# A change to a kernel

A Trainium2 kernel in Tile. Each change is traced through the code before it is run; then its result is given, and at the end why.

## The inputs

From the reference program:

~~~python
D_MODEL = 1024
BATCH = 1
SEQ = 512
DEPTH = 2
HEAD_DIM = 64
N_MEM_HEADS = 4
MEM_WIDTH = N_MEM_HEADS * HEAD_DIM
SEQ_WIDTH = D_MODEL - MEM_WIDTH
N_MEM = 256
ROPE_THETA = 10000.0
DSA_HEADS = SEQ_WIDTH // HEAD_DIM
IDX_HEADS = 8
IDX_DIM = 64
DSA_MAX_TOPK = 256
SPARSE_Q_BLOCK = 32
GLA_HEADS = 4
GLA_DV = SEQ_WIDTH // GLA_HEADS
GLA_DK = GLA_DV // 2
GLA_GATE_RANK = 16
GLA_TAU = 16.0
GLA_CHUNK = 64
N_GROUPS = 4
EXPERTS_PER_GROUP = 8
EXPERT_TOPK = 2
EXPERT_FF = 256
ALPHA = (2 * DEPTH) ** 0.25
BETA = (8 * DEPTH) ** -0.25
LN_EPS = 1e-5
RMS_EPS = 1e-6
N_DSA_LAYERS = (DEPTH + 1) // 2
N_GLA_LAYERS = DEPTH // 2
DSA_SPLITS = [SEQ_WIDTH, SEQ_WIDTH, SEQ_WIDTH, IDX_HEADS * IDX_DIM, IDX_DIM, IDX_HEADS, MEM_WIDTH]
GLA_SPLITS = [GLA_HEADS * GLA_DK, GLA_HEADS * GLA_DK, SEQ_WIDTH, SEQ_WIDTH, GLA_GATE_RANK, MEM_WIDTH]
DSA_IN_WIDTH = sum(DSA_SPLITS)
GLA_IN_WIDTH = sum(GLA_SPLITS)
kernel_name = "hybrid_dsa_gla_memory_hmoe_deepnorm"
~~~

The reference program's inputs, by name, type and shape:

~~~text
x: float32 [1, 512, 1024]
mem: float32 [1, 256, 1024]
positions: int32 [1, 512]
dsa_w_in: float32 [1, 1024, 3144]
dsa_idx_k_g: float32 [1, 64]
dsa_idx_k_b: float32 [1, 64]
gla_w_in: float32 [1, 1024, 2576]
gla_w_gate: float32 [1, 16, 384]
gla_b_gate: float32 [1, 384]
gla_norm_g: float32 [1, 192]
w_mem_kv: float32 [2, 1024, 512]
w_out: float32 [2, 1024, 1024]
ln1_g: float32 [2, 1024]
ln1_b: float32 [2, 1024]
ln2_g: float32 [2, 1024]
ln2_b: float32 [2, 1024]
moe_w_group: float32 [2, 1024, 4]
moe_b_group: float32 [2, 4]
moe_w_router: float32 [2, 4, 1024, 8]
moe_b_router: float32 [2, 4, 8]
moe_w13: float32 [2, 4, 8, 1024, 512]
moe_w2: float32 [2, 4, 8, 256, 1024]
~~~

## The kernel

This version passes the check below. Parts that the changes do not touch are left out, as marked.

~~~python
import itertools
import math
from contextlib import ExitStack, contextmanager, nullcontext
import numpy as np
import concourse.bass as bass
import concourse.tile as tile
from concourse import mybir
from concourse._compat import with_exitstack
F32 = mybir.dt.float32
F32R = mybir.dt.float32r
BF16 = mybir.dt.bfloat16
I32 = mybir.dt.int32
# ... lines 13 to 16 left out
S = 512
NT = S // P
D = 1024
KD = D // P
# ... lines 21 to 28 left out
NE = 32
FF = 256
CAP = 64
QE = 4
# ... lines 33 to 105 left out
class Block:
# ... lines 107 to 118 left out
    def free(self):
        self.arena.put(self)
class Arena:
# ... lines 122 to 131 left out
    def get(self, n, low=False):
# ... lines 133 to 135 left out
        for lo, hi in zip(edge[::2], edge[1::2]):
            for i in sorted({*range(lo, hi - u + 1, u), *range(hi - u, lo - 1, -u)}):
# ... lines 138 to 140 left out
        if best is None:
            raise MemoryError(f"{n} of {self.room()} free")
# ... lines 143 to 162 left out
class Ring:
    def __init__(self, arena, n, count):
        self.blocks = arena.many(count, n)
    def next(self):
        self.blocks.append(self.blocks.pop(0))
        return self.blocks[-1]
    def free(self, n=None):
        for _ in range(n or len(self.blocks)):
            self.blocks.pop(0).free()
# ... lines 172 to 196 left out
class Trunk:
# ... lines 198 to 207 left out
        self.ar = Arena(self.nc, ARENA)
# ... lines 209 to 242 left out
    def split(self, raw, hi, lo, eng=None):
        self.nc.scalar.activation(hi, raw, AF.Copy)
        (eng or self.nc.vector).tensor_sub(lo, raw, hi.bitcast(F32))
    def split_piece(self, view, n, q, kp=2, to=None):
        if not to and self.place in INPL:
# ... lines 248 to 250 left out
        hi, lo = to or (self.ar.get(kp * n), self.ar.get(kp * n))
        self.split(raw.v(kp * n), hi.v(kp * n, dt=F32R), lo.v(kp * n, dt=F32R))
        raw.free()
        return hi, lo, n, kp
    def split_later(self, view, n, q, kp):
        raw = self.ar.get(kp * n)
        self.nc.sync.dma_start(raw.v(kp, n), view[:, kp * q:kp * (q + 1), :])
        def rest():
            hi = self.ar.get(kp * n)
            self.split(raw.v(kp * n), hi.v(kp * n, dt=F32R), raw.v(kp * n, dt=F32R))
            return hi, raw, n, kp
# ... lines 262 to 264 left out
    def piece(self, pieces, k, c0=0, c1=None):
        hi, lo, n, kp = pieces[k // pieces[0][3]]
        at = (k % kp) * n + c0
        w = (n if c1 is None else c1) - c0
        return hi.v(w, dt=F32R, at=at), lo.v(w, dt=F32R, at=at)
    def free_pieces(self, pieces):
        for hi, lo, _, _ in pieces:
            hi.free()
            lo.free()
# ... lines 274 to 288 left out
        nc.vector.tensor_copy(self.before_b, self.c("before"))
# ... lines 290 to 306 left out
    def rope_tables(self):
# ... lines 308 to 344 left out
        tmp.free()
# ... lines 346 to 415 left out
    def attend_start(self):
        self.pr, self.pt = Ring(self.ar, 512, 3), Ring(self.ar, 512, 4)
    def attend_end(self):
        self.pr.free()
        self.pt.free()
# ... lines 421 to 511 left out
    def clear(self, Y, quarter):
# ... lines 513 to 516 left out
        zb.free()
    def dsa_layer(self, Y):
        nc, tc, ar = self.nc, self.tc, self.ar
# ... lines 520 to 544 left out
        qms, kds = Ring(ar, 256, 4), Ring(ar, P, 4)
# ... lines 546 to 574 left out
        for b in (kgb, qms, kds):
            b.free()
# ... lines 577 to 600 left out
        memory = self.mem_attention(qmT, kmT, vm, mix)
# ... lines 602 to 610 left out
        for half in range(2):
# ... lines 612 to 614 left out
            if half:
                run(choice)
                run(memory)
                for b in (self.rope_b, qiT_b, kiT_b, acc_b, qmT_b, kv_b):
                    b.free()
# ... lines 620 to 637 left out
        for b in (qT_b, kT_b, v_b, bias_b):
            b.free()
# ... lines 640 to 655 left out
    def post_mixer(self, layer, mix, xsrc, mixer):
        nc, ar, wk = self.nc, self.ar, self.wk
# ... lines 658 to 660 left out
        xb = ar.many(NT, D)
        for i in range(NT):
            nc.sync.dma_start(xb[i].v(D), xsrc[:, i, :])
        N = 256
        st = wk.tile([P, NT, D // N, 6], F32, name="lst", bufs=1)
        def project(c, i, w):
# ... lines 667 to 669 left out
            xa = xb[i].v(N, at=c * N)
            nc.vector.scalar_tensor_tensor(xa, xa, ALPHA, ps[:, :N], op0=OP.mult, op1=OP.add)
            nc.vector.bn_stats(st[:, i, c, :], xa)
        def norm(i):
            x = xb[i].v(D)
# ... lines 675 to 681 left out
        def turn(i):
            x = xb[i].v(D)
# ... lines 684 to 690 left out
        def logits(i):
            x, xT = xb[i].v(D), xTs[i]
# ... lines 693 to 696 left out
            self.copy_act(hi[i], x)
            nc.gpsimd.tensor_sub(lo[i], x, hi[i].bitcast(F32))
# ... lines 699 to 727 left out
        for c in range(done, NC):
# ... lines 729 to 739 left out
            hb, hi, lo = [], [], [b.v(D, dt=F32R) for b in xb]
            self.prefetch(layer)
            with self.in_order():
                for i in range(NT + 3):
                    if i < NT:
                        project(c, i, w)
                        norm(i)
                        for b in mix.tiles[i]:
                            b.free()
                        hb.append(ar.get(D))
                        hi.append(hb[i].v(D, dt=F32R))
# ... lines 751 to 759 left out
        for h, l in mix.cols.values():
            h.free()
            l.free()
        return xb, hb, hi, lo
# ... lines 764 to 915 left out
    def expert_hidden(self, xe, e4, w13):
        nc, wk = self.nc, self.wk
        h = self.mm([P, 512])
        for k in range(KD):
            w = w13(k)
            for c in range(2):
                nc.tensor.matmul(h[c * CAP:(c + 1) * CAP, 0:256], xe[k][:, e4 * CAP:(e4 + 1) * CAP],
                                 w[:, c * 256:(c + 1) * 256], start=(k == 0), stop=(k == KD - 1))
        sa = wk.tile([P, P], F32, name="sa")
        nc.scalar.activation(sa, h[:, 0:P], AF.Silu)
        nc.vector.tensor_mul(sa, sa, h[:, P:2 * P])
        t = self.transposes([sa])
        aT = wk.tile([P, P], F32, name="aT", bufs=3)
        nc.vector.tensor_copy(aT, t[:, 0, :])
        return aT
    def gather(self, q, hi, lo, meanwhile=()):
        nc, wk = self.nc, self.wk
        W = QE * CAP
        oh = wk.tile([P, NT, W], F32R, name="oh", bufs=1)
        for i, n in ((0, 2), (2, 1), (3, 1)) if not q else ((0, 2), (2, 2)):
            ins = nc.vector.tensor_tensor(oh[:, i:i + n].rearrange("p i (e c) -> p i e c", e=QE),
                                          self.c("iota")[:, None, None, 0:CAP].to_broadcast([P, n, QE, CAP]),
                                          self.slm[:, i:i + n, q * QE:(q + 1) * QE, None].to_broadcast([P, n, QE, CAP]),
                                          OP.is_equal)
        if meanwhile:
            with self.tc.issue_after(ins.ins):
                for f in meanwhile:
                    f()
        xe = [v[:, k] for v in (self.xe.next().v(KD // 2, W) for _ in range(2)) for k in range(KD // 2)]
        def products(k, tiles=range(NT)):
            for i in tiles:
                for part in (hi, lo):
                    nc.tensor.matmul(pss[k // 2][:, k % 2, :], part[i][:, k * P:(k + 1) * P], oh[:, i, :],
                                     start=(i == 0 and part is hi), stop=(i == NT - 1 and part is lo))
        pss = {}
        for k2 in range(KD // 2):
            if k2 not in pss:
                pss[k2] = self.mm([P, 2, W])
            ps = pss[k2]
            if q or k2 > 1:
                products(2 * k2)
                products(2 * k2 + 1)
            elif k2 == 0:
                pss[1] = self.mm([P, 2, W])
                for tiles in (range(NT - 1), (NT - 1,)):
                    products(0, tiles)
                    products(2, tiles)
                products(1)
                products(3)
            for kk in range(2):
                k = 2 * k2 + kk
                g, b = self.gT[:, 0, k:k + 1], self.gT[:, 1, k:k + 1]
                if kk:
                    nc.scalar.activation(xe[k], ps[:, kk, :], AF.Identity, bias=b, scale=g)
                else:
                    nc.vector.tensor_scalar(xe[k], ps[:, kk, :], g, b, op0=OP.mult, op1=OP.add)
        pi = self.pv([P, QE // 2, 2, 3])
        for j in range(QE // 2):
            e = q * QE + 2 * j
            for i in range(NT):
                nc.tensor.matmul(pi[:, j], oh[:, i, 2 * j * CAP:2 * (j + 1) * CAP], self.V[:, i, e:e + 2, :],
                                 start=(i == 0), stop=(i == NT - 1))
        val = self.sm.tile([P, QE // 2, 3], F32, name="val")
        for s in range(2):
            nc.vector.tensor_copy(val[s * CAP:(s + 1) * CAP], pi[s * CAP:(s + 1) * CAP, :, s, :])
        wt = self.sm.tile([P, QE // 2], F32, name="wts")
        nc.vector.tensor_add(wt, val[:, :, 1], val[:, :, 2])
        tmp = self.sm.tile([P, QE // 2], F32, name="slt")
        if q < NE // QE - UNG:
            nc.vector.tensor_scalar(tmp, val[:, :, 0], 0.5, 8192.0, op0=OP.is_lt, op1=OP.mult)
            idx = self.sm.tile([P, QE // 2], I32, name="idx")
            nc.vector.scalar_tensor_tensor(idx, val[:, :, 0], -1.0, tmp, op0=OP.add, op1=OP.add)
            return xe, wt, idx
        nc.vector.tensor_scalar(tmp, val[:, :, 0], S + 0.5, -float(S), op0=OP.is_gt, op1=OP.mult)
        nc.vector.tensor_add(tmp, tmp, val[:, :, 0])
        return xe, wt, tmp
    def moe(self, layer, hi, lo, hb, xb, Y, done):
        nc, wk, ar = self.nc, self.wk, self.ar
        NQ = NE // QE
        scat = []
        got, spread = self.gather(0, hi, lo, (self.routing_rows,)), []
        for q in range(NQ):
# ... lines 998 to 1011 stand in the diff
                    self.residual(layer, hb, xb)
                last = q == NQ - 1 and j == QE // 2 - 1
                fill = self.read_back(Y, hb) if last else None
                with self.in_order() if last and FPIN else nullcontext():
                    for s in range(2):
                        e4 = 2 * j + s
                        w = self.loaded.pop((layer, q * QE + e4))
                        aTs.append(self.expert_hidden(xe, e4, w[1].__getitem__))
                        ws.append(w)
                        for blk in w[0][0]:
                            blk.free()
                        if last and FILL == 0:
                            fill(2 * s)
                            fill(2 * s + 1)
# ... lines 1026 to 1031 stand in the diff
                if local:
                    yb = (ar.get(D), ar.get(D))
                    yh, yl = (b.v(D, dt=F32R) for b in yb)
                else:
                    ys = wk.tile([P, D], F32, name="ys", tag="ys")
                for c in range(2):
                    y = self.pv([P, 512])
                    for f in range(2):
                        for s in range(2):
                            nc.tensor.matmul(y[s * CAP:(s + 1) * CAP, :], aTs[s][:, f * CAP:(f + 1) * CAP],
                                             ws[s][2][2 * f + c], start=(f == 0), stop=(f == 1))
                    cs = slice(c * 512, (c + 1) * 512)
                    if local:
                        nc.scalar.activation(yh[:, cs], y, AF.Copy, scale=wt[:, j:j + 1])
                        nc.vector.scalar_tensor_tensor(yl[:, cs], y, wt[:, j:j + 1], yh[:, cs].bitcast(F32),
                                                       op0=OP.mult, op1=OP.subtract)
                    else:
                        nc.scalar.activation(ys[:, cs], y, AF.Copy, scale=wt[:, j:j + 1])
                for w in ws:
                    for blk in w[0][1]:
                        blk.free()
                if local:
                    ohb = ar.get(S)
                    oh = ohb.v(S, dt=F32R)
                    nc.vector.tensor_scalar(oh, self.c("iota"), idx[:, j:j + 1], None, op0=OP.is_equal)
                    spread.append((oh, yh, yl, (ohb, *yb)))
                    if q == NQ - 2 and j == 0:
                        continue
                    self.combine(layer, hb, spread, done if last else None)
                    for _, _, _, bs in spread:
                        for b in bs:
                            b.free()
                    spread = []
                    continue
                if (q, j) == OVF_AT:
                    self.overflow(layer, hi, lo, Y)
                st = nc.gpsimd.indirect_dma_start(
                    out=Y, out_offset=bass.IndirectOffsetOnAxis(ap=idx[:, j:j + 1], axis=0),
                    in_=ys, in_offset=None, bounds_check=2 * S - 1, oob_is_err=False)
                for s in scat:
                    self.tc.declare_no_dep(st.ins, s.ins, reason="rows of other slots")
                scat.append(st)
    def overflow(self, layer, hi, lo, Y):
        nc, tc, wk = self.nc, self.tc, self.wk
        bs = self.ar.many(2, 512)
        ob = self.ar.get(2048)
        count = nc.values_load(self.novf[0:1, 0:1], min_val=0, max_val=MAXBLK - 1)
        with tc.For_i(0, count, 1) as n:
            e = nc.values_load(self.ovf_e[0:1, bass.ds(n, 1)], engines=[mybir.EngineType.SP], min_val=0, max_val=NE - 1)
            pm = wk.tile([P, 3, NT], F32, name="opm", bufs=1)
            off = wk.tile([P, 1], F32, name="oof", bufs=1)
            nc.sync.dma_start(pm.rearrange("p a i -> p (a i)"), self.ovf_pm[bass.ds(e, 1)].rearrange("o p i -> p (o i)"))
            nc.sync.dma_start(off, self.ovf_off[0:1, bass.ds(n, 1)].to_broadcast([P, 1]))
            w13, w2 = (lambda k, src=src: self.load_rows(src, k, bs[k % 2])[0] for src in self.expert_rows(layer, e))
            nc.vector.tensor_scalar(pm[:, 0, :], pm[:, 0, :], off, None, op0=OP.subtract)
            oh = ob.v(NT, CAP)
            for i in range(NT):
                nc.vector.tensor_scalar(oh[:, i, :], self.c("iota")[:, 0:CAP], pm[:, 0, i:i + 1], None, op0=OP.is_equal)
            xe = [ob.v(CAP, at=256 + k * CAP) for k in range(KD)]
            ps = self.mm([P, KD, CAP])
            for k in range(KD):
                for i in range(NT):
                    for part in (hi, lo):
                        nc.tensor.matmul(ps[:, k, :], part[i].bitcast(F32)[:, k * P:(k + 1) * P], oh[:, i, :],
                                         start=(i == 0 and part is hi), stop=(i == NT - 1 and part is lo))
            for k in range(KD):
                nc.vector.tensor_scalar(xe[k], ps[:, k, :], self.gT[:, 0, k:k + 1], self.gT[:, 1, k:k + 1],
                                        op0=OP.mult, op1=OP.add)
            pi = self.pv([P, 512])
            for i in range(NT):
                nc.tensor.matmul(pi[:CAP, 0:2], oh[:, i, :], pm[:, 1:3, i], start=(i == 0), stop=(i == NT - 1))
            val = wk.tile([CAP, 2], F32, name="oval", bufs=1)
            nc.vector.tensor_copy(val, pi[:CAP, 0:2])
            big = wk.tile([CAP, 1], F32, name="obig", bufs=1)
            nc.vector.tensor_scalar(big, val[:, 0:1], 0.5, 8192.0, op0=OP.is_lt, op1=OP.mult)
            idx = wk.tile([CAP, 1], I32, name="oidx", bufs=1)
            nc.vector.scalar_tensor_tensor(idx, val[:, 0:1], -1.0, big, op0=OP.add, op1=OP.add)
            ys = wk.tile([P, D], F32, name="ys", tag="ys")
            aT = self.expert_hidden(xe, 0, w13)
            for c in range(2):
# ... lines 1112 to 1119 left out
        for blk in (*bs, ob):
            blk.free()
    def residual(self, layer, hb, xb):
        nc, ar = self.nc, self.ar
        gb = ar.get(D), ar.get(D)
        g, b = gb[0].v(D), gb[1].v(D)
        self.spread_norm("ln1_g", g)
        self.spread_norm("ln1_b", b)
        nc.gpsimd.tensor_scalar(b, b, ALPHA, None, op0=OP.mult)
        for i in range(NT):
            x = hb[i].v(D)
            nc.vector.tensor_add(x, hb[i].v(D, dt=F32R).bitcast(F32), xb[i].v(D, dt=F32R).bitcast(F32))
            nc.vector.scalar_tensor_tensor(x, x, ALPHA, g, op0=OP.mult, op1=OP.mult)
            nc.gpsimd.tensor_add(x, x, b)
        for blk in (*gb, *xb):
            blk.free()
    def read_back(self, Y, hb):
        nc, ar = self.nc, self.ar
# ... lines 1138 to 1141 left out
        def add(i):
            x, y = hb[i].v(D), yb[i].v(2, D)
# ... lines 1144 to 1151 left out
            if not YPE[i]:
                yb[i].free()
        self.yb = yb
        return add
    def combine(self, layer, hb, spread, done):
        nc, ar, sm = self.nc, self.ar, self.sm
        if done:
# ... lines 1159 to 1162 left out
            self.rows.free()
            sqb = ar.get(D)
        st = {}
        def add(i):
            x = hb[i].v(D)
# ... lines 1168 to 1179 left out
            if pe:
                self.yb[i].free()
# ... lines 1182 to 1243 left out
        for blk in (*hb, gb, sqb):
            blk.free()
    def gla_x(self):
        nc = self.nc
        xT = [(self.ar.get(4 * S), self.ar.get(4 * S), S, 4) for _ in range(2)]
        def fill(i, x2):
            for h in range(2):
                t = self.transposes([x2[:, (4 * h + j) * P:(4 * h + j + 1) * P] for j in range(4)])
                hi, lo = (b.v(4, S, dt=F32R)[:, :, i * P:(i + 1) * P] for b in xT[h][:2])
                self.copy_act(hi, t)
                nc.vector.tensor_sub(lo, t, hi.bitcast(F32))
        return xT, fill
    def gla_layer(self, x, kv, Y):
        nc, ar, wk = self.nc, self.ar, self.wk
# ... lines 1258 to 1294 left out
        az_b.free()
        a1T_b.free()
# ... lines 1297 to 1309 left out
        memory = self.mem_attention(qmT, kmT, vm, mix)
# ... lines 1311 to 1314 left out
        qmT_b.free()
        kv_b.free()
# ... lines 1317 to 1321 left out
        gt_b.free()
# ... lines 1323 to 1359 left out
        for b in (kT_b, qT_b, bT_b):
            b.free()
# ... lines 1362 to 1384 left out
        kl_b.free()
# ... lines 1386 to 1390 left out
    def gla_out(self, mix, atT, v, qb, st, sr, blocks):
# ... lines 1392 to 1430 left out
        for b in blocks:
            b.free()
    def gla_intra(self, kT, qT, bT, atT):
        nc, ar = self.nc, self.ar
        nc.gpsimd.memset(atT, 0.0)
        ad_b = ar.get(GH * NT * 32)
        ad = ad_b.v(GH * NT, 32)
        nc.gpsimd.memset(ad, 0.0)
        sizes = (64, 32, 16, 8, 4, 2, 1, 0)
        room = [ar.get(GH * S) for _ in range(IBUF)]
        def factors(li, B):
            f_b = room[li % IBUF]
            f = f_b.v(GH, S, parts=GDK)
            halves = lambda t: t.rearrange("p h (n u b) -> p (h n) u b", u=2, b=B)
            bv, fv, kv, qv = (halves(t) for t in (bT, f, kT, qT))
            n = GH * S // (2 * B)
            ref = bv[:, :, 0, B - 1:B].to_broadcast([GDK, n, B])
            nc.vector.tensor_sub(fv[:, :, 0, :], ref, bv[:, :, 0, :])
            nc.vector.tensor_sub(fv[:, :, 1, :], bv[:, :, 1, :], ref)
            nc.scalar.activation(f, f, AF.Exp)
            nc.gpsimd.tensor_mul(fv[:, :, 0, :], fv[:, :, 0, :], kv[:, :, 0, :])
            nc.vector.tensor_mul(fv[:, :, 1, :], fv[:, :, 1, :], qv[:, :, 1, :])
            return f
        def products(li, B, kk, qq):
            if B == 64:
                pps = [self.sc([64, 2, NT, 64]) for _ in range(2)]
                for h in range(GH):
                    for i in range(NT):
                        nc.tensor.matmul(pps[h // 2][:, h % 2, i, :], kk[:, h, i * P:i * P + 64],
                                         qq[:, h, i * P + 64:(i + 1) * P], start=True, stop=True)
                for a, pp in enumerate(pps):
                    nc.vector.tensor_copy(atT[0:64, 2 * a:2 * a + 2, :, 64:128], pp)
            elif B == 32:
                ps = self.sc([P, GH, NT, 32])
                for h in range(GH):
                    for i in range(NT):
                        for c in (0, 2):
                            o = i * P + c * 32
                            nc.tensor.matmul(ps[c * 32:(c + 1) * 32, h, i, :], kk[:, h, o:o + 32],
                                             qq[:, h, o + 32:o + 64], start=True, stop=True)
                for c in (0, 2):
                    nc.vector.tensor_copy(atT[c * 32:(c + 1) * 32, :, :, (c + 1) * 32:(c + 2) * 32],
                                          ps[c * 32:(c + 1) * 32])
            else:
                ps = self.sc([P, GH, NT, 32])
                for h in range(GH):
                    for i in range(NT):
                        for c in range(4):
                            o = i * P + c * 32
                            nc.tensor.matmul(ps[c * 32:(c + 1) * 32, h, i, :], kk[:, h, o:o + 32],
                                             qq[:, h, o:o + 32], start=True, stop=True)
                nc.vector.copy_predicated(ad, self.masks[:, li - 2, None, :].to_broadcast([P, GH * NT, 32]),
                                          ps.rearrange("p h i b -> p (h i) b"))
        waiting = []
        for li, B in enumerate(sizes):
            f = factors(li, B) if B else None
            waiting.append((li, B, kT if f is None else f, qT if f is None else f))
            if len(waiting) == IBUF:
                products(*waiting.pop(0))
            yield
        for w in waiting:
            products(*w)
            yield
        for b in room:
            b.free()
        for c in range(4):
            self.copy_act(atT[c * 32:(c + 1) * 32, :, :, c * 32:(c + 1) * 32].rearrange("p h i b -> p (h i) b"),
                          ad[c * 32:(c + 1) * 32])
        ad_b.free()
        self.dump("atT", atT)
    def run(self):
        nc = self.nc
        self.pools()
        self.nload, self.loaded = [0, 0], {}
        self.later, self.part = [], None
        xsrc = self.ins["x"].rearrange("(i p) d -> p i d", p=P)
        x2d = self.dram.tile([S, D], F32, name="x2d")
        Y = [self.dram.tile([2 * S, D], F32, name="Y", tag=f"Y{layer}") for layer in range(2)]
        self.place = 0
        with self.phase("dsa"):
            mix, mixer = self.dsa_layer(Y[0])
# ... lines 1512 to 1518 stand in the diff
                return
            with self.phase(f"moe{layer}"):
                if layer:
                    def done(i, x):
                        nc.scalar.dma_start(self.out[i * P:(i + 1) * P, :], x)
                else:
                    def done(i, x):
                        if not i:
                            self.next = self.gla_x()
                        self.next[1](i, x)
                        nc.scalar.dma_start(x2d[i * P:(i + 1) * P, :], x)
                self.moe(layer, hi, lo, hb, xb, Y[layer], done)
            if self.stop == f"x2_{layer}":
                return
            if layer == 0:
                self.place = 1
                with self.phase("gla"):
                    mix, mixer = self.gla_layer(self.next[0], self.kv, Y[1])
                xsrc = x2d.rearrange("(i p) d -> p i d", p=P)
@with_exitstack
def trunk_kernel(ctx: ExitStack, tc: tile.TileContext, ins, out, dbg=None, stop=None):
    Trunk(ctx, tc, ins, out, dbg, stop).run()
def layout(inp):
    f = lambda a: np.ascontiguousarray(a)
    g = {k: np.asarray(v) for k, v in inp.items()}
    x, mem = g["x"][0], g["mem"][0]
    r = {
        "x": f(x),
        "xT": f(x.T.reshape(KD, P, S).transpose(1, 0, 2)),
        "memT": f(mem.T.reshape(KD, P, NMEM).transpose(1, 0, 2)),
        "pos": f(g["positions"][0].reshape(NT, P).T),
        "consts": f(CONSTS),
    }
    for n in ("dsa_w_in", "dsa_idx_k_g", "dsa_idx_k_b", "gla_w_in", "gla_norm_g", "w_mem_kv", "w_out",
              "ln1_g", "ln1_b", "ln2_g", "ln2_b"):
        r[n] = f(g[n])
    r["ln1T"] = f(np.stack([g["ln1_g"], g["ln1_b"]], 1).reshape(2, 2, KD, P).transpose(0, 3, 1, 2))
    r["wg"] = f(np.concatenate([g["gla_w_gate"][0], g["gla_b_gate"]], 0))
    wr = np.concatenate([g["moe_w_group"], g["moe_w_router"].transpose(0, 2, 1, 3).reshape(2, D, NE)], 2)
    r["wr"] = f(wr.reshape(2, KD, P, 36).transpose(0, 2, 1, 3))
    r["br"] = f(np.concatenate([g["moe_b_group"], g["moe_b_router"].reshape(2, NE)], 1))
    w13 = g["moe_w13"].reshape(2, NE, KD, P, 2, 2, P)
    r["w13"] = f(w13.transpose(0, 1, 3, 2, 5, 4, 6).reshape(2, NE, P, KD, 512))
    r["w2"] = f(g["moe_w2"].reshape(2, NE, 2, P, D).transpose(0, 1, 3, 2, 4))
    return r
def build(nc, arrays, dbg_shapes=None, stop=None):
    ins = {n: nc.dram_tensor("in_" + n, a.shape, mybir.dt.from_np(a.dtype), kind="ExternalInput").ap()
           for n, a in arrays.items()}
    out = nc.dram_tensor("out_0_dram", (S, D), F32, kind="ExternalOutput").ap()
    dbg = {n: nc.dram_tensor("dbg_" + n, s, F32, kind="ExternalOutput").ap() for n, s in (dbg_shapes or {}).items()}
    with tile.TileContext(nc) as tc:
        trunk_kernel(tc, ins, out, dbg, stop)
def kernel(**inputs):
    import concourse.bacc as bacc
    from concourse.bass_utils import run_bass_kernel_spmd
    nc = bacc.Bacc("TRN2", target_bir_lowering=False, num_devices=1)
    arrays = layout(inputs)
    build(nc, arrays)
    r = run_bass_kernel_spmd(nc, [{"in_" + n: a for n, a in arrays.items()}], core_ids=[0])
    return r.results[0]["out_0_dram"].reshape(1, S, D)
~~~

## The check

Each version is built for the chip and then run in the instruction-level simulator with its race detector on. The run must end, and the outputs must be finite and agree with the reference within bounds. A version can fail by a data race, a semaphore race, a deadlock, NaN or inf, wrong values, a read of memory that it has not written, or a refusal by the build. The simulator fills memory that was never written with NaN and refuses most reads of bytes that still belong to an earlier tile. Tile gives a tile its slot at its first write; tiles of one tag take their slots in the order in which the code first writes them, while other ready work may be reordered; a deadlock over slots is found when the kernel is built. The race detector takes semaphore waits and drains, with what follows from them, as order. Queue order serves between TensorE's matmuls and transposes, except in the row-tile case below; on another engine it does not order a compute instruction's write after an earlier compute instruction's read, whatever the distance. It also counts as data races, when nothing orders them, two engines on one PSUM bank and 32-partition quadrant, reads included; two matmuls from different row tiles of one tiling mode into one bank and quadrant; and two Pool instructions in which different Q7 cores both read or both write the same 16 partitions, the cores being counted from each operand's start partition. A wait on an engine's compute instruction covers its earlier compute instructions. Most reads of SBUF or PSUM bytes last written under another tensor's name are refused, padding included.

## Change 1, to the kernel above

~~~diff
--- before.py
+++ after.py
@@ -998,14 +998,10 @@
             xe, wt, idx = got
             for j in range(QE // 2):
                 aTs, ws = [], []
-                if j == 1 and q + 1 < NQ:
-                    got = self.gather(q + 1, hi, lo)
                 if (q, j) == KV_AT and not layer and not KV1A:
                     self.kv = run(self.mem_kv(1))
                 if (q, j) == LIST_AT:
                     self.overflow_list()
-                if q == NQ - 1 and j == 0:
-                    self.xe.free(2)
                 late = j == 1 and q + 2 == NQ
                 self.prefetch(layer, *([D, D] if late else KEEP.get((q, j), ())))
                 if late:
@@ -1026,6 +1022,8 @@
                     if last and FILL == 1:
                         for i in range(NT):
                             fill(i)
+                if j == 1 and q + 1 < NQ:
+                    got = self.gather(q + 1, hi, lo)
                 if last:
                     self.xe.free()
                 local = q >= NQ - UNG
@@ -1512,7 +1510,7 @@
         for layer in range(2):
             with self.phase(f"post{layer}"):
                 xb, hb, hi, lo = self.post_mixer(layer, mix, xsrc, mixer)
-                self.xe = Ring(self.ar, D, 4)
+                self.xe = Ring(self.ar, D, 2)
                 self.load_norms(layer)
                 self.prefetch(layer)
             if self.stop == f"route{layer}":
~~~

### Trace

1. The hunks in order.
 - Hunk 1 removes `got = self.gather(q + 1, hi, lo)` from the head of j == 1, and removes `self.xe.free(2)` at q = 7, j = 0.
 - Hunk 2 puts the gather back after both `expert_hidden` calls of j == 1, ahead of `local`. It touches the xe blocks, `oh`, the `mm` and `pv` PSUM tiles and the `sm` tiles.
 - Hunk 3 sets `Ring(self.ar, D, 4)` to 2. Each block is 1024 words, 4 KiB per partition.

2. Ring of two. `gather` calls `self.xe.next()` twice, each viewed as (4, 256), which is 1024 words and fills one block. With four blocks, gather 0 takes A, B and gather 1 takes C, D. With two, gather 1 writes A, B again. Does it overwrite xe of q = 0 before its last reader? Readers are the matmuls in `expert_hidden(xe, ...)` for j = 0 and j = 1, and all four calls are now traced before gather(1). Tile tracks write-after-read, so the activation and tensor_scalar writes to `xe[k]` wait for those matmuls. The middle trip q = 3 and the last gather (q = 6 fetches 7) have the same form. This costs overlap only.

3. Frees. `free(n)` pops n blocks. At q = 7 the old ring held two dead blocks, which `free(2)` returned; the new ring holds only live ones. The final `self.xe.free()` comes after the last `expert_hidden`, and gives back both. No double free and no leak. Whether `prefetch` spends the 8 KiB gained earlier cannot be read, as its lines are left out, so no space total is formed.

4. Small tiles. `xe, wt, idx = got` is taken at the top of q, so rebinding `got` in j == 1 leaves `wt[:, j:j + 1]` and `idx[:, j:j + 1]` on the old tiles. In both versions gather(q + 1) precedes the scaling and scatter of j = 1, so the number of live `wts`, `idx` and `slt` tiles is unchanged. `aT` has bufs=3 with two live across the gather, and gather allocates none. That holds.

5. What now lies between the old and the new gather position? At j == 1, among others: the guarded lines of `mem_kv` and `overflow_list`, `prefetch`, and
`late = j == 1 and q + 2 == NQ`
`if late:` followed by `self.residual(layer, hb, xb)`.
NQ = 32 / 4 = 8, so late holds at q = 6, j = 1. This is exactly the trip in which gather(7) is issued. For q = 0 to 5 residual does not run, and hi and lo are intact.

6. Does residual touch the gather's operands? In `post_mixer`, `hi.append(hb[i].v(D, dt=F32R))` and `lo = [b.v(D, dt=F32R) for b in xb]`: hi lies in the hb blocks, lo in the xb blocks. `residual` takes `x = hb[i].v(D)`, writes `tensor_add(x, hi, lo)`, then `x * ALPHA * g`, then `+ b`, all into hb[i], for i = 0 to 3. It ends with `for blk in (*gb, *xb): blk.free()`. So after it, hb no longer holds hi, and the bytes of lo are back in the arena for any later `get`.

7. Then gather(7) runs `nc.tensor.matmul(pss[k // 2]..., part[i][:, k * P:(k + 1) * P], oh[:, i, :])` for `part in (hi, lo)`. In the former order this matmul came before residual. Now it reads hb after the F32 writes. No line rebuilds hi between them, so that operand is certainly destroyed.

8. How does it show? The write was through `hb[i].v(D)`, an F32 view; the read goes through hi, an F32R view. The body of `v` is left out. The printed code tells the two apart: residual itself reads `hb[i].v(D, dt=F32R).bitcast(F32)` where plain `hb[i].v(D)` would serve if there were only one tensor, and the overflow reads `part[i].bitcast(F32)`. That points to one tensor name per dtype over the same bytes. A read of hi after the F32 write is then a read of bytes last written under another name, which is refused. On the lo side the blocks are only freed; a later `get` may hand them to other data.

9. Could it be a race instead? Residual's VectorE and GpSimd writes precede the matmul in traced order, so if Tile sees the overlap by address it places the waits, and the read is ordered but of the wrong contents. Were `v` a plain alias, the eight slots' tokens for experts 28 to 31 would be gathered from ALPHA-scaled, shifted rows plus stale lo: finite and wrong.

10. Weighing. The ring, frees and small tiles hold. The certain fault is gather(7) reading hi and lo after residual has overwritten hb and freed xb, in layer 0 already. It is expected to be met first as a refused read of bytes owned by another tensor; wrong values come second, should views share one name.

Verdict before the run: it reads memory that it has not written, or goes out of bounds (chance of passing: 4 in 100).

### Result

The version read memory that it had not written, or went out of bounds.

~~~text
RuntimeError: Attempt to read data for sbuf tensor blk274_4052 (id: 769) accessed memory that's potentially conflicting with
  - blk421_6355 (line 131, id: 1060)
~~~

## Trying a fix

Steps 5 to 8 found this. blk274_4052 (id 769) is likely the hi or lo view that gather(7) reads, and blk421_6355 (line 131, id 1060) the later holder. Moving only `residual` below the gather keeps the two-block ring and still precedes `combine`.

~~~diff
--- before.py
+++ after.py
@@ -1005,6 +1005,4 @@
                 late = j == 1 and q + 2 == NQ
                 self.prefetch(layer, *([D, D] if late else KEEP.get((q, j), ())))
-                if late:
-                    self.residual(layer, hb, xb)
                 last = q == NQ - 1 and j == QE // 2 - 1
                 fill = self.read_back(Y, hb) if last else None
@@ -1025,4 +1023,6 @@
                 if j == 1 and q + 1 < NQ:
                     got = self.gather(q + 1, hi, lo)
+                if late:
+                    self.residual(layer, hb, xb)
                 if last:
                     self.xe.free()
~~~

The last gather now reads hi and lo before `residual` overwrites hb and frees xb. The space kept by `[D, D]` in `prefetch` still serves gb, and between them the code only frees w13 blocks; by `local` the same blocks are held as before. `combine` still follows `residual`. Remaining risks are arena placement and a fault of the two-block ring that the first one hid; both look small. Chance of passing: 87 in 100.

The patched version passed the check.

The run confirms that the moved `residual` call removes the refused read and that the two-block ring fits; the patched version was not run on a chip. It does not show whether the block read was hi or lo; that it was one of the two is what the try marks as likely. The patch cures the fault and keeps the whole change. It gives up tracing `residual` ahead of the `expert_hidden` calls of q = 6, j = 1. No other printed place needs mending.

## Why change 1 failed

Code that destroys a buffer in place must be traced after the last reader of its old contents. Tile orders conflicting accesses as the code gives them and does not restore values. Before the change the last gather stood at the head of j = 1, ahead of `residual`, and that position alone protected hi and lo.

By the code a chip would be harmed too: experts 28 to 31 would be fed the scaled residual as hi, with lo already added in and its blocks freed (not run).

The trace in hindsight. The verdict before the run was right, and steps 5 to 7 decided it. One count in step 9 is false: "the eight slots' tokens for experts 28 to 31" should be four experts, QE = 4, of CAP = 64 slots each, 256 slots. Step 8 left the body of `v` unseen and inferred a separate tensor per dtype; the message fits that without proving which block. Step 3 left the space that `prefetch` takes open; the patched version, with the same ring of two, settles that it fits.

To carry over. When a call that reads buffers is moved later, list every call it now follows and check whether one of them overwrites or frees those buffers in place, including under a condition true in only one trip.
